# A change to a kernel

A Trainium2 kernel in raw Bass. Each change is traced through the code before it is run; then its result is given, and at the end why.

## The inputs

From the reference program:

~~~python
D_MODEL = 1024
BATCH = 1
SEQ = 1024
DEPTH = 1
HEAD_DIM = D_MODEL // 16
ATTN_HEADS = 6
ATTN_WIDTH = ATTN_HEADS * HEAD_DIM
ATTN_PATTERNS = ((128, 1), (512, 4), (2048, 16))
HEADS_PER_PATTERN = ATTN_HEADS // len(ATTN_PATTERNS)
CONV_GROUPS = 4
CONV_WIDTH = CONV_GROUPS * HEAD_DIM
CONV_TAPS = 31
LRU_HEADS = 6
LRU_WIDTH = LRU_HEADS * HEAD_DIM
LRU_CONV_TAPS = 4
LRU_C = 8.0
MIX_WIDTH = ATTN_WIDTH + CONV_WIDTH + LRU_WIDTH
D_FF = 4 * D_MODEL
RMS_EPS = 1e-6
LN_EPS = 1e-5
Q0 = 0
K0 = Q0 + ATTN_WIDTH
V0 = K0 + ATTN_WIDTH
CA0 = V0 + ATTN_WIDTH
CG0 = CA0 + CONV_WIDTH
LG0 = CG0 + CONV_WIDTH
LX0 = LG0 + LRU_WIDTH
IN_COLS = LX0 + LRU_WIDTH
DEPTH_2 = 2
N_META = 16
POOL_WIDTH = D_MODEL // 2
POOL_WINDOWS = (2, 4, 8, 16)
POOL_GROUPS = len(POOL_WINDOWS)
POOL_GROUP_DIM = POOL_WIDTH // POOL_GROUPS
N_HEADS = 8
QK_NOPE_DIM = 64
QK_ROPE_DIM = 32
QK_HEAD_DIM = QK_NOPE_DIM + QK_ROPE_DIM
V_HEAD_DIM = 64
MLA_WIDTH = N_HEADS * V_HEAD_DIM
KV_LORA_RANK = 256
def setup_inputs(seed=0):
    out = dict(first_inputs(seed))
    for name, value in second_inputs(seed + 1).items():
        if name != "x":
            out[name + "_2"] = value
    return out
def setup_inputs(seed=0):
    import zlib
    import numpy as np
    out = dict(_drawn_inputs(seed))
    spreads = {}
    factors = {'norm1_g': 5.015,
     'conv_dw_b': 4.877,
     'conv_ln_g': 7.251,
     'conv_ln_b': 8.0,
     'lru_ba': 8.0,
     'lru_bx': 8.0,
     'norm2_g': 3.235,
     'final_g': 2.85,
     'meta_tokens_2': 4.621,
     'norm_gain_2': 8.0,
     'pool_scale_2': 8.0,
     'q_a_norm_gain_2': 8.0,
     'kv_a_norm_gain_2': 8.0,
     'w_q_b_2': 2.707,
     'q_norm_gain_2': 8.0,
     'k_norm_gain_2': 8.0}
    for name, (base, spread) in spreads.items():
        noise = np.random.default_rng([zlib.crc32(name.encode()), seed]).standard_normal(out[name].shape)
        drawn = base * np.exp(spread * noise) if base else spread * noise
        out[name] = __import__('jax').numpy.asarray(drawn.astype(out[name].dtype))
    for name, factor in factors.items():
        out[name] = (out[name] * factor).astype(out[name].dtype)
    return out
~~~

## The kernel

This version passes the check below. Parts that the changes do not touch are left out, as marked.

~~~python
from contextlib import ExitStack
import numpy as np
import concourse.bass as bass
from concourse import mybir
F32 = mybir.dt.float32
F32R = mybir.dt.float32r
I32 = mybir.dt.int32
ALU = mybir.AluOpType
ACT = mybir.ActivationFunctionType
AX = mybir.AxisListType.X
P = 128
DM = 1024
KC = DM // P
T1 = 1024
META = 16
T2 = T1 + META
TP = 1044
TB = -(-TP // P)
# ... lines 19 to 24 stand in the diff
ATTN_HEADS, HD = 6, 64
PATTERNS = ((128, 1), (512, 4), (2048, 16))
CONV_TAPS, LRU_TAPS = 31, 4
DFF = 4096
FG = 4
GROUPS = DFF // P // FG
MH, NOPE, ROPE, VD = 8, 64, 32, 64
# ... lines 32 to 34 left out
UW = 1024
PARAM_COLS = {}
def _columns():
    at = 0
# ... lines 39 to 43 left out
        PARAM_COLS[name] = at
        at += n
    return at
NPARAM = _columns()
# ... lines 48 to 76 left out
    def step(self, k=1):
        self.n += k
    def value(self, back=0):
        n = self.n - back
        return n if self.reg is None else self.reg * self.per + n
    def wait(self, eng, back=0):
        if self.reg is None and self.n - back <= 0:
            return
        eng.wait_ge(self.sem, self.value(back))
class Loop:
    def __init__(self, reg, times, counts):
        self.times, self.counts = times, counts
        for c, per in counts:
            c.reg, c.per, c.start = reg, per, c.n
    def end(self):
        for c, per in self.counts:
            assert c.n - c.start == per, (c.sem, c.n - c.start, per)
            c.reg, c.n = None, c.start + per * self.times
UNITS_Z = 19
Z_BEFORE = 10
# ... lines 97 to 100 left out
def build(nc, xT, metaT, pos, params, consts, bands, lru_w, wstream, outT):
    with ExitStack() as ctx:
        def sem(name):
            return ctx.enter_context(nc.semaphore(name))
        start = -(-nc.sbuf_base // 64) * 64
        at = [start]
        def place(name, cols, dt=F32, offset=None):
# ... lines 108 to 113 left out
        X_, _ = place("residual", KC * TP)
# ... lines 115 to 119 left out
        C_, _ = place("shape_consts", NCONST)
        V_, _ = place("params", NPARAM)
        S_, _ = place("small", 64)
# ... lines 123 to 127 left out
        X, Ah, Al = chunks(X_, KC, TP), chunks(Ah_, KC, TP), chunks(Al_, KC, TP)
        Wraw, Wh, Wl = chunks(Wraw_, 2, UW), chunks(Wh_, 2, UW), chunks(Wl_, 2, UW)
        R, F, G = chunks(R_, NR, RW), chunks(F_, 8, RW), chunks(G_, 8, RW)
        ident, ones = C_[:, 0:128], C_[:, 128:256]
        ones96 = C_[:, 256:384]
        def param(name, i=0, rows=slice(0, P)):
            c = PARAM_COLS[name] + i
            return V_[rows, c:c + 1]
        PRING = 6
        QP = 3 * P
# ... lines 138 to 170 left out
        ENDS = [max(n for n in range(NB) if BLOCKS[n][0] == pc) for pc in range(NQP)]
# ... lines 172 to 201 left out
        acc = ctx.enter_context(nc.psum_tensor("acc", [P, 2, 3, 512], F32))
        aux = ctx.enter_context(nc.psum_tensor("aux", [P, 2, 512], F32))
        acc_q, acc_n = acc[:, 0, 0, :], acc[:, 0, 2, :]
        acc_s, acc_r = (acc[:, 1, 0, :], acc[:, 1, 1, :]), (acc[:, 0, 1, :], acc[:, 1, 2, :])
        spill_x = nc.dram_tensor("spill_x", (P, KC * TP), F32, kind="Internal").ap()
        spill_m = nc.dram_tensor("spill_m", (P, KC * TP), F32, kind="Internal").ap()
        spill_t = nc.dram_tensor("spill_t", (P, TP), F32, kind="Internal").ap()
        spill_g = nc.dram_tensor("spill_g", (P, KC * TP), F32, kind="Internal").ap()
        sems = {}
        for name in tuple(f"x_in{j}" for j in range(KC)) + tuple(f"reload{j}" for j in range(KC)) + (
# ... lines 212 to 225 left out
            "rough_ready", "rough_max", "max_ready", "max_turned", "max_row",
# ... lines 227 to 238 stand in the diff
                ("norm", 1, 0, 3), ("norm", 1, 3, 8), ("norm", 2, 0, 8)),
# ... lines 240 to 243 left out
        def acc_view(s, pieces, rows=slice(0, P)):
# ... lines 245 to 281 left out
                    pool.wait_ge(sems["unit_done"], n - 1)
# ... lines 283 to 289 left out
                        pool.wait_ge(sems["unit_done"], i * 2 + (s - 1))
# ... lines 291 to 313 left out
        def _(pe):
# ... lines 315 to 320 left out
            def take(s):
                free[s].wait(pe)
                free[s].step()
            def take_aux(s):
                aux_free[s].wait(pe)
                aux_free[s].step()
# ... lines 327 to 354 left out
            def wide_two(pieces, arrive, ws):
                for s in range(2):
                    unit.step()
                    unit_hi.step()
                    take(s)
                for k in range(KC):
                    pe.wait_ge(arrive[0], arrive[1] + k + 1)
                    for s in range(2):
                        if k == 0:
                            pe.wait_ge(unit.sem, unit.value(1 - s))
                        ins = chunk_products(s, ws[s], 0, k, k, P, Ah, Al, pieces, k == 0, k == KC - 1)
                        if k == KC - 1:
                            ins.then_inc(sems["unit_done"], 1)
# ... lines 368 to 383 left out
                        ins.then_inc(sems["unit_done"], 1)
            def wide_last(ks, ws):
                for s, i in led_pair():
# ... lines 387 to 391 left out
                    if i == KC - 1:
                        ins.then_inc(sems["unit_done"], 1)
                    elif s == 1:
                        ins.then_inc(sems["a_used"], 1)
            def next_unit():
                unit.step()
                unit_hi.step()
                pe.wait_ge(unit_hi.sem, unit_hi.value())
            def await_low():
                pe.wait_ge(unit.sem, unit.value())
# ... lines 402 to 462 stand in the diff
                pe.wait_ge(sems["sum_ready"], c["sum_ready"].value())
                n, w = pieces
                for p in range(n):
                    ins = nc.tensor.matmul(acc[:, s, p, 0:w], ones, squares[:, p * w:p * w + w],
                                           start=True, stop=True)
                ins.then_inc(ready[s], 1)
# ... lines 469 to 471 left out
            wide_two(PIECES1, (sems["a_ready"], a0), (0, 1))
            with pe.Fori(0, Z_BEFORE // 2 - 1) as i:
                loop = Loop(i, Z_BEFORE // 2 - 1, [(unit, 2), (unit_hi, 2), (free[0], 1), (free[1], 1)])
# ... lines 475 to 518 left out
            for g in range(3):
# ... lines 520 to 526 left out
                for j in range(2):
                    for b in range(2):
                        scores(g, j, b)
                    for b in range(2):
# ... lines 531 to 554 left out
                        ins.then_inc(ready[b], 1)
                        c["to_pe"].step()
                        pe.wait_ge(sems["to_pe"], c["to_pe"].value())
                        take_aux(0)
                        nc.tensor.matmul(aux[64 * j:64 * j + 64, 0, :], ones[:, 0:64], DG[:, 0:512],
                                         start=True, stop=True).then_inc(aux_ready[0], 1)
# ... lines 561 to 572 stand in the diff
                        if j == 0 and s == 0:
                            c["f_ready"].step(FG)
# ... lines 575 to 587 stand in the diff
                u = [ws0]
# ... lines 589 to 602 stand in the diff
                    c["f_ready"].step()
                    pe.wait_ge(sems["f_ready"], c["f_ready"].value())
                    matrix(j % 2, w, j * 128, [j], P, G, G[:, 4:8, :], PIECES2, None,
                           None if j < 3 else sems["unit_done"])
# ... lines 607 to 616 left out
                               None if s == 0 else sems["unit_done"])
# ... lines 618 to 639 left out
                            pe.wait_ge(sems["a_ready"], a_count + j + 1)
# ... lines 641 to 654 left out
                            pe.wait_ge(sems["a_ready"], a_count + j + 3)
# ... lines 656 to 819 left out
                for j in range(4):
                    next_unit()
                    w = ws()
                    for s in range(2):
                        if j == 0 and s == 0:
                            c["f_ready"].step(4)
                        matrix(s, w, s * 512, range(4), P, Fy[0], Fy[1], PIECES2,
                               c["f_ready"] if j == 0 and s == 0 else None,
                               None if s == 0 else sems["unit_done"])
                wide_led(PIECES2, (sems["a_ready"], a_count), (ws(), ws()))
                for j in range(2, KC - 2):
                    wide(j % 2, ws(), PIECES2)
                if l == LAYERS - 1:
# ... lines 833 to 839 stand in the diff
        def _(act):
            c = counts()
            free = (c["free0"], c["free1"])
            ready = (c["ready0"], c["ready1"])
            aux_free = (c["aux_free0"], c["aux_free1"])
            aux_ready = (c["aux_ready0"], c["aux_ready1"])
            unit = c["unit_done"]
            def do(ins, name="act_step"):
                ins.then_inc(sems[name], 1)
                c[name].step()
            def after(name="act_step"):
                c[name].wait(act)
            def await_unit(s):
                unit.step()
                act.wait_ge(unit.sem, unit.value())
            def await_ready(s):
                ready[s].step()
                act.wait_ge(ready[s].sem, ready[s].value())
            def release(ins, s):
                do(ins, f"free{s}")
            def copy(out, in_, scale=1.0):
                return nc.scalar.activation(out, in_, ACT.Copy, scale=scale)
# ... lines 862 to 869 left out
            def norm_scale(width, pieces, s, rs, dim, n):
                await_ready(s)
                release(nc.scalar.activation(cut(rs, pieces), acc_view(s, pieces), ACT.Ln,
                                             scale=1.0 / dim, bias=eps_col(1e-6, P)), s)
                after(f"free{s}")
                do(nc.scalar.activation(rs[:, 0:width], rs[:, 0:width], ACT.Exp, scale=-0.5), "rs_ready")
            def norm_stats(src, n, width, pieces, s, slots, rs, dim, eps, arrive):
                for j in range(n):
# ... lines 878 to 893 stand in the diff
                                c["piece_free"].step()
# ... lines 895 to 916 stand in the diff
            for j in range(KC):
                act.dma_start(X[:, j, META:T2], xT[P * j:P * j + P, :]).then_inc(sems[f"x_in{j}"], 16)
# ... lines 919 to 921 left out
            act.wait_ge(sems["to_act"], c["to_act"].value())
# ... lines 923 to 930 left out
            def recurrent_gates(j):
                if j:
                    c["to_act"].step()
                    act.wait_ge(sems["to_act"], c["to_act"].value())
                await_ready(0)
                release(nc.scalar.activation(cut(X[:, 0, :], PIECES1), acc_view(0, PIECES1), ACT.Sigmoid,
                                             bias=param("lbx", j)), 0)
# ... lines 938 to 943 left out
                act.wait_ge(sems["to_act"], c["to_act"].value())
# ... lines 945 to 948 left out
                act.wait_ge(sems["to_act"], c["to_act"].value())
# ... lines 950 to 997 left out
                act.wait_ge(sems["to_act"], c["to_act"].value())
                do(nc.scalar.activation(R[:, 2 + j, 0:T1], X[:, 2 + j, 0:T1], ACT.Sigmoid), "to_dve")
            log_and_exp()
            act.wait_ge(sems["a_ready"], 8 + 3)
# ... lines 1002 to 1015 left out
                        act.wait_ge(sems["to_act"], c["to_act"].value())
# ... lines 1017 to 1047 left out
            act.wait_ge(sems["to_act"], c["to_act"].value())
# ... lines 1049 to 1053 left out
            act.wait_ge(sems["to_act"], c["to_act"].value())
# ... lines 1055 to 1062 left out
            for j in range(KC - 2):
                updated(j % 2)
                square(X[:, j, META:T2], j, [t[:, 0:T1] for t in SQ])
                if j == 4:
                    c["to_act"].step()
                    act.wait_ge(sems["to_act"], c["to_act"].value())
                    do(nc.scalar.activation(R[:, 16, 0:TP], R[:, 16, 0:TP], ACT.Sin))
                    after()
                    rot = slice(ROPE, 2 * ROPE)
                    do(nc.scalar.activation(R[rot, 16, 0:TP], R[rot, 17, 0:TP], ACT.Sin,
                                            scale=param("sign", 0, rot)))
# ... lines 1074 to 1123 stand in the diff
                                            ACT.Sigmoid), "to_dve")
# ... lines 1125 to 1291 left out
                for j in range(4):
                    unit.step()
# ... lines 1294 to 1300 stand in the diff
                if last:
                    for j in range(KC):
                        updated(j % 2)
                        act.dma_start(outT[P * j:P * j + P, :], X[:, j, META:T2]).then_inc(sems["stored"], 16)
                    act.wait_ge(sems["stored"], 16 * KC)
        @block.vector
        def _(dve):
            c = counts()
            free = (c["free0"], c["free1"])
            ready = (c["ready0"], c["ready1"])
            aux_free = (c["aux_free0"], c["aux_free1"])
# ... lines 1312 to 1314 left out
            def do(ins, name="dve_step"):
                ins.then_inc(sems[name], 1)
                c[name].step()
                c[name].wait(dve)
            def await_unit():
                unit.step()
                dve.wait_ge(unit.sem, unit.value())
            def await_ready(s):
                ready[s].step()
                dve.wait_ge(ready[s].sem, ready[s].value())
            def await_free(s):
                free[s].step()
                free[s].wait(dve)
            def from_act():
                c["to_dve"].step()
                dve.wait_ge(sems["to_dve"], c["to_dve"].value())
# ... lines 1331 to 1371 stand in the diff
            def add_square(j, n, slots, cols, last="sum_ready"):
                c["sq_ready"].step()
                if j == 0:
                    return
                dve.wait_ge(sems["sq_ready"], c["sq_ready"].value())
                total = slots[0][:, cols]
                do(vec.tensor_tensor(total, total, slots[1 + j % 2][:, cols], ALU.add),
                   last if j == n - 1 else "sq_free" if j <= n - 3 else "dve_step")
            def normalise(n, src, gain, rs, y, width):
                c["rs_ready"].step()
                dve.wait_ge(sems["rs_ready"], c["rs_ready"].value())
                for j in range(n):
                    do(vec.scalar_tensor_tensor(y[:, 0:width], src(j), param(gain, j), rs[:, 0:width],
                                                ALU.mult, ALU.mult))
# ... lines 1386 to 1391 stand in the diff
            from_act()
            do(vec.tensor_tensor(S_[:, 9:12], S_[:, 9:12], S_[:, 6:9], ALU.add))
            do(vec.tensor_scalar_mul(S_[:, 9:12], S_[:, 9:12], 8.0))
# ... lines 1395 to 1438 left out
                do(vec.tensor_scalar(X[:, 1, full], X[:, 7, full], S_[:, 9 + j:10 + j], None, ALU.mult), "to_act")
# ... lines 1440 to 1476 left out
            dve.wait_ge(sems["rs_ready"], c["rs_ready"].value())
# ... lines 1478 to 1558 left out
            do(vec.tensor_tensor(top, top, R[:, 5, full], ALU.add), "to_act")
# ... lines 1560 to 1564 left out
            def add_to_residual(j, s, pieces, c0, width):
                x = X[:, j, c0:c0 + width].rearrange("p (a b) -> p a b", a=pieces[0])
                do(vec.tensor_tensor(x, acc_view(s, pieces), x, ALU.add), f"free{s}")
# ... lines 1568 to 1588 left out
                do(vec.tensor_scalar(cs, ang, pi, -pi, ALU.min, ALU.max), "to_act")
            dve.wait_ge(sems["xre_in"], 16)
            for j in range(KC - 2):
                await_unit()
# ... lines 1593 to 1599 left out
# ... lines 1600 to 1614 stand in the diff
                    else:
# ... lines 1616 to 1646 stand in the diff
                    u = R[:, g, :]
                    bufs = (X_[:, 4 * TP:4 * TP + 1060], X_[:, 6 * TP:6 * TP + 1060])
                    cur, first = u, 0
# ... lines 1650 to 1694 left out
                dve.wait_ge(sems["t_in"], 16 * (l + 1))
# ... lines 1696 to 1715 left out
                    dve.wait_ge(sems["rs_ready"], c["rs_ready"].value())
# ... lines 1717 to 1735 left out
                do(vec.tensor_copy(S_[:, 40:41], S_[:, 60:61]), "to_act")
# ... lines 1737 to 1848 left out
                do(vec.tensor_copy(S_[:, 40:41], S_[:, 60:61]), "to_act")
                for j in range(2, 4):
                    split(X[:, j, :], Fy[0][:, j, wide], Fy[1][:, j, wide], "f_ready")
                do(vec.tensor_copy(S_[:, 40:41], S_[:, 60:61]), "to_act")
# ... lines 1853 to 1862 left out
                    do(vec.tensor_tensor(y, y, X[:, j, :], ALU.add), "to_act")
# ... lines 1864 to 1882 left out
        at = 0
# ... lines 1884 to 1894 left out
    cols = [cg, cg + P, ca, ca + P] + [lx + P * j for j in range(3)] + [lg + P * j for j in range(3)]
# ... lines 1896 to 1902 left out
    up, down = rows(w["w_up"][0]), rows(w["w_down"][0])
# ... lines 1904 to 2009 left out
~~~

## The check

Each version is built for the chip and then run in the instruction-level simulator with its race detector on. The run must end, and the outputs must be finite and agree with the reference within bounds. A version can fail by a data race, a semaphore race, a deadlock, NaN or inf, wrong values, a read of memory that it has not written, or a refusal by the build. The simulator fills memory that was never written with NaN and refuses most reads of bytes that still belong to an earlier tile. The race detector takes semaphore waits and drains, with what follows from them, as order. Queue order serves between TensorE's matmuls and transposes, except in the row-tile case below; on another engine it does not order a compute instruction's write after an earlier compute instruction's read, whatever the distance. It also counts as data races, when nothing orders them, two engines on one PSUM bank and 32-partition quadrant, reads included; two matmuls from different row tiles of one tiling mode into one bank and quadrant; and two Pool instructions in which different Q7 cores both read or both write the same 16 partitions, the cores being counted from each operand's start partition. A wait on an engine's compute instruction covers its earlier compute instructions. Most reads of SBUF or PSUM bytes last written under another tensor's name are refused, padding included.

## Change 1, to the kernel above

~~~diff
--- before.py
+++ after.py
@@ -19,6 +19,13 @@
 LAYERS = 2
 PIECES1 = (2, 512)
 PIECES2 = (3, 348)
+CUTS1 = (META, META + 512, T2)
+CUTS2 = (0, 348, 696, TP)
+CUTS_MID = (META, 348, 696, T2)
+def own_columns(p, cuts):
+    off = META if cuts == CUTS1 else 0
+    return cuts[p] - off, cuts[p + 1] - off
+EPS = 1e-6
 RW = 1060
 NR = 19
 NEG = -1e30
@@ -227,12 +234,16 @@
             "s_ready", "p_in",
             "piece_done", "piece_free", "piece_squared", "piece_total", "piece_summed", "piece_scale",
             "piece_y", "piece_hi", "piece_lo",
+            "gain_squared", "gain_root", "meta_squared", "meta_summed", "meta_scale", "weighed", "plain",
+            "weighed_free", "plain_free", "x1_squared", "x1_total", "x1_summed", "x1_scale", "x1_done",
             "pv_done", "pv_ready0", "pv_ready1", "inv_ready", "inv_used", "av_free0", "av_free1",
         ):
             sems[name] = sem(name)
         block = ctx.enter_context(nc.Block())
         SQ = (R[:, 8, :], R[:, 9, :], R[:, 12, :])
         SQL = ((R[:, 6, :], R[:, 3, :], R[:, 2, :]), (R[:, 7, :], R[:, 1, :], R[:, 0, :]))
+        SPILL_ORDER = (2, 4, 5, 6, 7, 0, 1, 3)
+        SPILLED = (16 * KC, 16 * KC + 16)
         NORM_ORDER = {
             2: (("add", 0), ("norm", 0, 0, 4), ("add", 1), ("norm", 0, 4, 6), ("norm", 0, 6, 8), ("norm", 1, 0, 8)),
             3: (("add", 0), ("norm", 0, 0, 3), ("add", 1), ("norm", 0, 3, 5), ("norm", 0, 5, 8), ("add", 2),
@@ -402,61 +413,106 @@
             def wide(s, ws, pieces, arrive=None, ks=range(KC), m=P):
                 next_unit()
                 matrix(s, ws, 0, ks, m, Ah, Al, pieces, arrive, sems["unit_done"])
-            def sum_piece(p, w):
+            def sum_piece(p, cuts):
+                a, b = own_columns(p, cuts)
                 c["piece_total"].step()
                 pe.wait_ge(sems["piece_total"], c["piece_total"].value())
                 if p >= 2:
                     pe.wait_ge(sems["piece_scale"], c["piece_total"].value() - 2)
-                nc.tensor.matmul(aux[:, p % 2, 0:w], ones, R[:, 8, p * w:p * w + w], start=True,
+                nc.tensor.matmul(aux[:, p % 2, 0:b - a], ones, R[:, 8, a:b], start=True,
                                  stop=True).then_inc(sems["piece_summed"], 1)
-            def piece_products(s, ws, p, w, k, first, end):
-                for t, (wt, x) in enumerate(((Wh, Ah), (Wh, Al), (Wl, Ah))):
+            def piece_products(s, ws, p, w, k, first, end, parts=(0, 1, 2)):
+                pairs = ((Wh, Ah), (Wh, Al), (Wl, Ah))
+                for t in parts:
+                    wt, x = pairs[t]
                     ins = nc.tensor.matmul(acc[:, s, p, 0:w], wt[:, ws, k * P:k * P + P],
                                            x[:, k, p * w:p * w + w], start=(first and t == 0), stop=(end and t == 2))
                 return ins
-            def close_two(ws, pieces):
+            def close_two(ws, pieces, cuts):
                 n, w = pieces
                 for p in range(n):
                     for s in range(2):
                         if p == 0:
                             next_unit()
+                            take(s)
+                            for k in range(KC):
+                                piece_products(s, ws[s], p, w, k, k == 0, False, (0, 1))
                             await_low()
+                            for k in range(KC):
+                                ins = piece_products(s, ws[s], p, w, k, False, k == KC - 1, (2,))
+                            ins.then_inc(sems["piece_done"], 1)
+                        else:
+                            for k in range(KC):
+                                ins = piece_products(s, ws[s], p, w, k, k == 0, k == KC - 1)
+                                if k == KC - 1:
+                                    ins.then_inc(sems["piece_done" if p < n - 1 else "unit_done"], 1)
+                                if s == 0 and k == 4:
+                                    sum_piece(p - 1, cuts)
+            def close_down(ws, cuts):
+                n = len(cuts) - 1
+                next_unit()
+                await_low()
+                pairs = ((Wh, F), (Wh, F[:, 4:8, :]), (Wl, F))
+                for p in range(n):
+                    a, b = cuts[p] - META, cuts[p + 1] - META
+                    for s in range(2):
+                        if p == 0:
                             take(s)
-                        for k in range(KC):
-                            ins = piece_products(s, ws[s], p, w, k, k == 0, k == KC - 1)
-                            if k == KC - 1:
-                                ins.then_inc(sems["piece_done" if p < n - 1 else "unit_done"], 1)
-                            if p and s == 0 and k == 4:
-                                sum_piece(p - 1, w)
-            def open_two(ws, pieces):
+                        for k in range(FG):
+                            for t, (wt, x) in enumerate(pairs):
+                                ins = nc.tensor.matmul(acc[:, s, p, 0:b - a],
+                                                       wt[:, ws, s * 512 + k * P:s * 512 + k * P + P], x[:, k, a:b],
+                                                       start=(k == 0 and t == 0), stop=(k == FG - 1 and t == 2))
+                            if k == FG - 1:
+                                if p < n - 1:
+                                    ins.then_inc(sems["piece_done"], 1)
+                                else:
+                                    ins.then_inc(ready[0] if s == 0 else sems["unit_done"], 1)
+                            if p and s == 1 and k == 1:
+                                sum_piece(p - 1, cuts)
+            def open_two(ws, pieces, cuts):
                 n, w = pieces
                 lo0 = c["piece_lo"].n
                 free0 = c["piece_free"].n
                 c["piece_lo"].step(n * KC)
                 c["piece_free"].step(2 * (n - 1))
-                for p in range(n):
-                    ahead = 4 if p == 0 else 0
-                    at = 0
-                    for j in range(KC + ahead):
-                        for s, k in ((0, j), (1, j - ahead)):
-                            if not 0 <= k < KC:
-                                continue
+                ahead = 4
+                def begin(p, s):
+                    if p < n - 1:
+                        pe.wait_ge(sems["piece_free"], free0 + 2 * p + s + 1)
+                    else:
+                        take(s)
+                def arrived(p, k):
+                    pe.wait_ge(sems["piece_lo"], lo0 + KC * p + k + 1)
+                next_unit()
+                begin(0, 0)
+                for k in range(ahead):
+                    arrived(0, k)
+                    piece_products(0, ws[0], 0, w, k, k == 0, False, (0, 1))
+                await_low()
+                for k in range(ahead):
+                    piece_products(0, ws[0], 0, w, k, False, False, (2,))
+                sum_piece(n - 1, cuts)
+                next_unit()
+                begin(0, 1)
+                for k in range(KC):
+                    if k + ahead < KC:
+                        arrived(0, k + ahead)
+                        piece_products(0, ws[0], 0, w, k + ahead, False, k + ahead == KC - 1)
+                    piece_products(1, ws[1], 0, w, k, k == 0, False, (0, 1))
+                await_low()
+                for k in range(KC):
+                    piece_products(1, ws[1], 0, w, k, False, k == KC - 1, (2,))
+                for p in range(1, n):
+                    for k in range(KC):
+                        for s in range(2):
                             if k == 0:
-                                if p == 0:
-                                    next_unit()
-                                    await_low()
-                                if p < n - 1:
-                                    pe.wait_ge(sems["piece_free"], free0 + 2 * p + s + 1)
-                                else:
-                                    take(s)
+                                begin(p, s)
                             if s == 0:
-                                pe.wait_ge(sems["piece_lo"], lo0 + KC * p + k + 1)
+                                arrived(p, k)
                             ins = piece_products(s, ws[s], p, w, k, k == 0, k == KC - 1)
                             if p == n - 1 and k == KC - 1:
                                 ins.then_inc(sems["unit_done"], 1)
-                            at += 1
-                            if p == 0 and at == 8:
-                                sum_piece(n - 1, w)
             def norm_sum(s, pieces, squares):
                 take(s)
                 c["sum_ready"].step()
@@ -561,12 +617,19 @@
             wide_two(PIECES1, (sems["a_ready"], 8), (1, 0))
             for j in range(2, KC - 2):
                 wide(j % 2, (j + 1) % 2, PIECES1)
-            close_two((1, 0), PIECES1)
-            open_two((1, 0), PIECES1)
-            def expand_group(first):
+            close_two((1, 0), PIECES1, CUTS1)
+            open_two((1, 0), PIECES1, CUTS1)
+            def expand_group(first=False, last=False):
                 for j in range(2 if first else 0, FG):
                     wide(j % 2, (j + 1) % 2, PIECES1)
-                for j in range(4):
+                if last:
+                    pe.wait_ge(sems["meta_squared"], 1)
+                    take_aux(1)
+                    for t in range(KC):
+                        ins = nc.tensor.matmul(aux[:, 1, 0:META], ones, R[:, 17, META * t:META * t + META],
+                                               start=(t == 0), stop=(t == KC - 1))
+                    ins.then_inc(sems["meta_summed"], 1)
+                for j in range(3 if last else 4):
                     next_unit()
                     ws = (j + 1) % 2
                     for s in range(2):
@@ -575,13 +638,15 @@
                         matrix(s, ws, s * 512, range(4), P, F, F[:, 4:8, :], PIECES1,
                                c["f_ready"] if j == 0 and s == 0 else None,
                                None if s == 0 else sems["unit_done"])
-            expand_group(True)
-            with pe.Fori(0, GROUPS - 1) as i:
-                loop = Loop(i, GROUPS - 1, [(unit, FG + 4), (unit_hi, FG + 4), (free[0], FG // 2 + 4),
+            expand_group(first=True)
+            with pe.Fori(0, GROUPS - 2) as i:
+                loop = Loop(i, GROUPS - 2, [(unit, FG + 4), (unit_hi, FG + 4), (free[0], FG // 2 + 4),
                                             (free[1], FG // 2 + 4), (c["f_ready"], FG)])
-                expand_group(False)
+                expand_group()
                 loop.end()
-            norm_sum(0, PIECES1, R[:, 8, :])
+            expand_group(last=True)
+            aux_free[1].wait(pe)
+            close_down(0, CUTS_MID)
             a_count = 16
             ws0 = N_UNITS1 % 2
             for l in range(LAYERS):
@@ -589,14 +654,17 @@
                 def ws():
                     u[0] ^= 1
                     return u[0] ^ 1
-                if l == 0:
-                    norm_sum(0, PIECES2, R[:, 8, :])
-                    wide_two(PIECES2, (sems["a_ready"], a_count), (ws(), ws()))
-                    a_count += 8
-                else:
-                    open_two((ws(), ws()), PIECES2)
+                open_two((ws(), ws()), PIECES2, CUTS_MID if l == 0 else CUTS2)
                 for j in range(2, 8):
                     wide(j % 2, ws(), PIECES2)
+                    if l == 0 and j == 2:
+                        pe.wait_ge(sems["x1_total"], 1)
+                        pe.wait_ge(sems["piece_scale"], c["piece_total"].value())
+                        for p in range(2):
+                            take_aux(p)
+                            ins = nc.tensor.matmul(aux[:, p, :], ones, R[:, 16, CUTS1[p]:CUTS1[p + 1]],
+                                                   start=True, stop=True)
+                        ins.then_inc(sems["x1_summed"], 1)
                 next_unit()
                 w = ws()
                 for j in range(4):
@@ -833,7 +901,7 @@
                     for j in range(KC - 2, KC):
                         wide(j % 2, ws(), PIECES2)
                 else:
-                    close_two((ws(), ws()), PIECES2)
+                    close_two((ws(), ws()), PIECES2, CUTS2)
                 a_count += 8
                 ws0 = u[0]
         @block.scalar
@@ -878,16 +946,20 @@
                     arrive(j)
                     square(src(j), j, [t[:, 0:width] for t in slots])
                 norm_scale(width, pieces, s, rs, dim, n)
-            def norm_pieces(x0, pieces):
-                n, w = pieces
+            def norm_pieces(cuts, root=None):
+                n = len(cuts) - 1
+                if root is None:
+                    unit.step(2)
+                else:
+                    unit.step()
+                    ready[0].step()
                 for s in range(2):
-                    unit.step()
                     free[s].step()
                 sq = (R[:, 9, :], R[:, 12, :])
                 y = (R[:, 11, :], R[:, 18, :])
                 for at, step in enumerate(NORM_ORDER[n]):
                     p = step[1]
-                    cols = slice(p * w, p * w + w)
+                    cols, own = slice(cuts[p], cuts[p + 1]), slice(*own_columns(p, cuts))
                     if step[0] == "add":
                         for s in range(2):
                             if p < n - 1:
@@ -895,22 +967,24 @@
                                 c["piece_free"].wait(act)
                             else:
                                 free[s].wait(act)
-                            do(nc.scalar.activation(sq[s][:, cols], X[:, KC - 2 + s, x0 + p * w:x0 + p * w + w],
-                                                    ACT.Square), "piece_squared")
+                            do(nc.scalar.activation(sq[s][:, own], X[:, KC - 2 + s, cols], ACT.Square,
+                                                    scale=1.0 if root is None else root(KC - 2 + s)),
+                               "piece_squared")
                     else:
                         for j in range(step[2], step[3]):
                             c["piece_y"].step()
                             act.wait_ge(sems["piece_y"], c["piece_y"].value())
-                            do(copy(Ah[:, j, cols], y[j % 2][:, cols]), "piece_hi")
+                            do(copy(Ah[:, j, own], y[j % 2][:, own]), "piece_hi")
                     if at in NORM_SCALE_AFTER[n]:
                         p = NORM_SCALE_AFTER[n].index(at)
-                        cols = slice(p * w, p * w + w)
+                        own = slice(*own_columns(p, cuts))
                         c["piece_summed"].step()
                         act.wait_ge(sems["piece_summed"], c["piece_summed"].value())
-                        do(nc.scalar.activation(R[:, 10, cols], aux[:, p % 2, 0:w], ACT.Ln, scale=1.0 / DM,
-                                                bias=eps_col(1e-6, P)))
+                        do(nc.scalar.activation(R[:, 10, own], aux[:, p % 2, 0:cuts[p + 1] - cuts[p]], ACT.Ln,
+                                                scale=1.0 / DM,
+                                                bias=eps_col(EPS, P) if root is None else S_[:, 59:60]))
                         after()
-                        do(nc.scalar.activation(R[:, 10, cols], R[:, 10, cols], ACT.Exp, scale=-0.5), "piece_scale")
+                        do(nc.scalar.activation(R[:, 10, own], R[:, 10, own], ACT.Exp, scale=-0.5), "piece_scale")
             def eps_col(eps, rows):
                 col = 60 if eps == 1e-6 else 61
                 return S_[0:rows, col:col + 1]
@@ -1074,50 +1148,93 @@
                     after()
                     act.dma_start(spill_t, R[:, 16, 0:TP]).then_inc(sems["t_spilled"], 16)
                     log_and_exp()
-            norm_pieces(META, PIECES1)
+            norm_pieces(CUTS1)
             act.dma_start(X[:, :, 0:META], metaT.rearrange("(c p) t -> p c t", p=P)).then_inc(sems["meta_in"], 16)
-            with act.Fori(0, GROUPS) as i:
-                loop = Loop(i, GROUPS, [(unit, FG + 4), (free[0], FG // 2 + 4), (free[1], FG // 2 + 4),
-                                        (ready[0], 4)])
+            def rectify():
                 for j in range(FG):
                     s = j % 2
                     await_unit(s)
                     release(nc.scalar.activation(cut(R[:, 12 + j, :], PIECES1), acc_view(s, PIECES1),
                                                  ACT.Relu), s)
+            with act.Fori(0, GROUPS - 1) as i:
+                loop = Loop(i, GROUPS - 1, [(unit, FG + 4), (free[0], FG // 2 + 4), (free[1], FG // 2 + 4),
+                                            (ready[0], 4)])
+                rectify()
                 unit.step(4)
                 ready[0].step(4)
                 free[0].step(4)
                 free[1].step(4)
                 loop.end()
-            def both_free():
-                for s in range(2):
-                    free[s].wait(act)
+            act.wait_ge(sems["meta_in"], 16)
+            act.wait_ge(sems["gain_squared"], 1)
             log_and_exp()
-            both_free()
-            norm_stats(lambda j: X[:, j, META:T2], KC, T1, PIECES1, 0, SQ, R[:, 10, :],
-                       DM, 1e-6, lambda j: None)
+            do(nc.scalar.activation(S_[:, 0:8], S_[:, 0:8], ACT.Ln, bias=eps_col(EPS, P)))
+            after()
+            do(nc.scalar.activation(S_[:, 0:8], S_[:, 0:8], ACT.Exp, scale=0.5), "gain_root")
+            do(nc.scalar.activation(R[:, 17, 0:KC * META].rearrange("p (c t) -> p c t", c=KC), X[:, :, 0:META],
+                                    ACT.Square), "meta_squared")
+            rectify()
+            act.wait_ge(sems["meta_summed"], 1)
+            do(nc.scalar.activation(R[:, 17, 128:128 + META], aux[:, 1, 0:META], ACT.Ln, scale=1.0 / DM,
+                                    bias=eps_col(EPS, P)), "aux_free1")
+            c["aux_free1"].wait(act)
+            do(nc.scalar.activation(R[:, 17, 128:128 + META], R[:, 17, 128:128 + META], ACT.Exp, scale=-0.5),
+               "meta_scale")
+            def gain_root(j):
+                return S_[:, j:j + 1]
+            mid = slice(META, T2)
+            act.wait_ge(sems["gain_root"], 1)
+            for j in range(KC - 2):
+                s = j % 2
+                if s:
+                    unit.step()
+                else:
+                    ready[0].step()
+                free[s].step()
+                free[s].wait(act)
+                if j > 2:
+                    act.wait_ge(sems["weighed_free"], j - 2)
+                do(nc.scalar.activation((R[:, 8, mid], R[:, 9, mid], R[:, 12, mid])[0 if j == 0 else 1 + j % 2],
+                                        X[:, j, mid], ACT.Square, scale=gain_root(j)), "weighed")
+                if j > 2:
+                    act.wait_ge(sems["plain_free"], j - 2)
+                do(nc.scalar.activation((R[:, 16, mid], R[:, 13, mid], R[:, 14, mid])[0 if j == 0 else 1 + j % 2],
+                                        X[:, j, mid], ACT.Square), "plain")
             def by_signal(j):
                 c["to_act"].step()
                 act.wait_ge(sems["to_act"], c["to_act"].value())
             for l in range(LAYERS):
                 last = l == LAYERS - 1
                 if l == 0:
-                    act.wait_ge(sems["meta_in"], 16)
-                    norm_stats(lambda j: X[:, j, :], KC, TP, PIECES2, 0, SQ, R[:, 10, :],
-                               DM, 1e-6, by_signal)
+                    norm_pieces(CUTS_MID, gain_root)
+                    for s in range(2):
+                        do(nc.scalar.activation(R[:, 13 + s, mid], X[:, KC - 2 + s, mid], ACT.Square), "x1_squared")
                 else:
                     for j in range(KC - 2):
                         updated(j % 2)
                         square(X[:, j, :], j, [t[:, 0:TP] for t in SQ])
-                    norm_pieces(0, PIECES2)
-                act.dma_start(spill_x, X_[:]).then_inc(sems["spilled"], 16)
+                    norm_pieces(CUTS2)
+                    act.dma_start(spill_x, X_[:]).then_inc(sems["spilled"], 16)
                 act.wait_ge(sems["t_spilled"], 16)
-                act.dma_start(R[:, 17, 0:TP], spill_t).then_inc(sems["t_in"], 16)
+                def residual_scale():
+                    act.wait_ge(sems["x1_summed"], 1)
+                    for p in range(2):
+                        do(nc.scalar.activation(R[:, 13, CUTS1[p]:CUTS1[p + 1]], aux[:, p, :], ACT.Ln,
+                                                scale=1.0 / DM, bias=eps_col(EPS, P)), f"aux_free{p}")
+                    c["aux_free1"].wait(act)
+                    do(nc.scalar.activation(R[:, 13, mid], R[:, 13, mid], ACT.Exp, scale=-0.5), "x1_scale")
                 for j in range(4):
                     await_unit(j % 2)
                     if j == 0:
                         by_signal(0)
                     release(copy(cut(R[:, j, 16:], PIECES2), acc_view(j % 2, PIECES2)), j % 2)
+                    if l == 0 and j == 1:
+                        residual_scale()
+                if l == 0:
+                    for i, j in enumerate(SPILL_ORDER):
+                        act.wait_ge(sems["x1_done"], i + 1)
+                        act.dma_start(spill_x[:, TP * j:TP * j + TP], X[:, j, :]).then_inc(sems["spilled"], 16)
+                act.dma_start(R[:, 17, 0:TP], spill_t).then_inc(sems["t_in"], 16)
                 for j in range(4):
                     await_unit(j % 2)
                     do(nc.scalar.activation(cut(R[:, 4 + j, :], PIECES2), acc_view(j % 2, PIECES2),
@@ -1294,7 +1411,7 @@
                     ready[0].step()
                     free[0].step()
                     free[1].step()
-                act.wait_ge(sems["spilled"], 16 * (l + 1))
+                act.wait_ge(sems["spilled"], SPILLED[l])
                 for j in range(KC):
                     by_signal(0)
                     reload(X[:, j, :], spill_x, j)
@@ -1331,41 +1448,42 @@
             def split(src, hi, lo, name):
                 do(vec.tensor_copy(hi, src))
                 do(vec.tensor_tensor(lo, src, hi.bitcast(F32), ALU.subtract), name)
-            def norm_pieces(x0, pieces, gain):
-                n, w = pieces
+            def norm_pieces(cuts, gain, down=False):
+                n = len(cuts) - 1
                 sq, total = (R[:, 9, :], R[:, 12, :]), R[:, 8, :]
                 y = (R[:, 11, :], R[:, 18, :])
-                scaled = [0]
                 for step in NORM_ORDER[n]:
                     p = step[1]
-                    cols = slice(p * w, p * w + w)
+                    cols, own = slice(cuts[p], cuts[p + 1]), slice(*own_columns(p, cuts))
                     if step[0] == "add":
                         for s in range(2):
-                            x = X[:, KC - 2 + s, x0 + p * w:x0 + p * w + w]
+                            x = X[:, KC - 2 + s, cols]
                             if p < n - 1:
                                 c["piece_done"].step()
                                 dve.wait_ge(sems["piece_done"], c["piece_done"].value())
+                            elif down and s == 0:
+                                await_ready(0)
                             else:
                                 await_unit()
-                            do(vec.tensor_tensor(x, acc[:, s, p, 0:w], x, ALU.add),
+                            do(vec.tensor_tensor(x, acc[:, s, p, 0:cuts[p + 1] - cuts[p]], x, ALU.add),
                                "piece_free" if p < n - 1 else f"free{s}")
                         for s in range(2):
                             c["piece_squared"].step()
                             dve.wait_ge(sems["piece_squared"], c["piece_squared"].value())
-                            do(vec.tensor_tensor(total[:, cols], total[:, cols], sq[s][:, cols], ALU.add),
+                            do(vec.tensor_tensor(total[:, own], total[:, own], sq[s][:, own], ALU.add),
                                "piece_total" if s else "dve_step")
                         continue
                     def low(j):
                         c["piece_hi"].step()
                         dve.wait_ge(sems["piece_hi"], c["piece_hi"].value())
-                        do(vec.tensor_tensor(Al[:, j, cols], y[j % 2][:, cols], Ah[:, j, cols].bitcast(F32),
+                        do(vec.tensor_tensor(Al[:, j, own], y[j % 2][:, own], Ah[:, j, own].bitcast(F32),
                                              ALU.subtract), "piece_lo")
                     if step[2] == 0:
                         c["piece_scale"].step()
                         dve.wait_ge(sems["piece_scale"], c["piece_scale"].value())
                     for j in range(step[2], step[3]):
-                        do(vec.scalar_tensor_tensor(y[j % 2][:, cols], X[:, j, x0 + p * w:x0 + p * w + w],
-                                                    param(gain, j), R[:, 10, cols], ALU.mult, ALU.mult), "piece_y")
+                        do(vec.scalar_tensor_tensor(y[j % 2][:, own], X[:, j, cols], gain(j), R[:, 10, own],
+                                                    ALU.mult, ALU.mult), "piece_y")
                         if j > step[2]:
                             low(j - 1)
                     low(step[3] - 1)
@@ -1386,6 +1504,7 @@
                     split(y[:, 0:width], Ah[:, j, 0:width], Al[:, j, 0:width], "a_ready")
             dve.wait_ge(sems["consts_in"], 32)
             do(vec.memset(S_[:, 0:62], 1e-6))
+            do(vec.memset(S_[:, 59:60], EPS * EPS))
             do(vec.memset(S_[:, 61:62], 1e-5), "to_act")
             do(vec.tensor_scalar(S_[:, 9:12], V_[:, PARAM_COLS["lam"]:PARAM_COLS["lam"] + 3], -1.0, 0.0,
                                  ALU.mult, ALU.max))
@@ -1600,15 +1719,18 @@
                 if j == 3:
                     sine_arguments()
             add_square(KC - 3, KC - 2, SQ, full, "dve_step")
-            norm_pieces(META, PIECES1, "norm2")
-            with dve.Fori(0, GROUPS) as i:
-                loop = Loop(i, GROUPS, [(unit, FG + 4), (free[0], FG // 2 + 4), (free[1], FG // 2 + 4),
-                                        (ready[0], 4), (c["f_ready"], FG), (c["dve_step"], 2 * FG)])
+            norm_pieces(CUTS1, lambda j: param("norm2", j))
+            do(vec.memset(X[:, :, T2:TP], 0.0))
+            def square_group():
                 for j in range(FG):
                     unit.step()
                     await_free(j % 2)
                     do(vec.tensor_tensor(R[:, 11, full], R[:, 12 + j, full], R[:, 12 + j, full], ALU.mult))
                     split(R[:, 11, full], F[:, j, full], F[:, 4 + j, full], "f_ready")
+            with dve.Fori(0, GROUPS - 1) as i:
+                loop = Loop(i, GROUPS - 1, [(unit, FG + 4), (free[0], FG // 2 + 4), (free[1], FG // 2 + 4),
+                                            (ready[0], 4), (c["f_ready"], FG), (c["dve_step"], 2 * FG)])
+                square_group()
                 for j in range(KC):
                     if j % 2:
                         await_unit()
@@ -1616,31 +1738,55 @@
                         await_ready(0)
                     add_to_residual(j, j % 2, PIECES1, META, T1)
                 loop.end()
-            ready[0].step()
-            free[0].step()
-            do(vec.memset(X[:, :, T2:TP], 0.0))
+            final, first = PARAM_COLS["final"], PARAM_COLS["n2_0"]
+            do(vec.tensor_tensor(S_[:, 8:16], V_[:, final:final + 8], V_[:, first:first + 8], ALU.mult))
+            do(vec.tensor_tensor(S_[:, 0:8], V_[:, final:final + 8], V_[:, final:final + 8], ALU.mult),
+               "gain_squared")
+            square_group()
+            dve.wait_ge(sems["meta_in"], 16)
+            dve.wait_ge(sems["meta_scale"], 1)
+            meta = R[:, 17, 256:256 + KC * META].rearrange("p (c t) -> p c t", c=KC)
+            do(vec.tensor_tensor(meta, X[:, :, 0:META], R[:, 17, 128:128 + META].unsqueeze(1).to_broadcast([P, KC, META]),
+                                 ALU.mult))
             for j in range(KC):
-                add_square(j, KC, SQ, full)
-            c["rs_ready"].step()
-            dve.wait_ge(sems["rs_ready"], c["rs_ready"].value())
-            for j in range(KC):
-                do(vec.scalar_tensor_tensor(X[:, j, META:T2], X[:, j, META:T2], param("final", j),
-                                            R[:, 10, full], ALU.mult, ALU.mult), "to_act")
-                if j:
-                    add_square(j - 1, KC, SQ, slice(0, TP))
-            add_square(KC - 1, KC, SQ, slice(0, TP))
+                do(vec.tensor_scalar(meta[:, j, :], meta[:, j, :], param("n2_0", j), None, ALU.mult))
+            do(vec.tensor_copy(Ah[:, :, 0:META], meta))
+            do(vec.tensor_tensor(Al[:, :, 0:META], meta, Ah[:, :, 0:META].bitcast(F32), ALU.subtract))
+            for t in (Ah, Al):
+                do(vec.tensor_copy(t[:, :, T2:TP], X[:, :, T2:TP]))
+            mid = slice(META, T2)
+            totals = ((R[:, 8, mid], R[:, 9, mid], R[:, 12, mid], "weighed"),
+                      (R[:, 16, mid], R[:, 13, mid], R[:, 14, mid], "plain"))
+            for j in range(KC - 2):
+                if j % 2:
+                    await_unit()
+                else:
+                    await_ready(0)
+                add_to_residual(j, j % 2, PIECES1, META, T1)
+                if j > 1:
+                    for slots in totals:
+                        dve.wait_ge(sems[slots[3]], j)
+                        do(vec.tensor_tensor(slots[0], slots[0], slots[1 + (j - 1) % 2], ALU.add), slots[3] + "_free")
+            for slots in totals:
+                dve.wait_ge(sems[slots[3]], KC - 2)
+                do(vec.tensor_tensor(slots[0], slots[0], slots[1 + (KC - 3) % 2], ALU.add), slots[3] + "_free")
             wide = slice(0, TP)
-            dve.wait_ge(sems["meta_in"], 16)
             for l in range(LAYERS):
                 last = l == LAYERS - 1
                 if l == 0:
-                    ready[0].step()
-                    free[0].step()
-                    normalise(KC, lambda j: X[:, j, :], f"n2_{l}", R[:, 10, :], R[:, 11, :], TP)
+                    norm_pieces(CUTS_MID, lambda j: S_[:, 8 + j:9 + j], down=True)
+                    for s in range(2):
+                        dve.wait_ge(sems["x1_squared"], s + 1)
+                        do(vec.tensor_tensor(R[:, 16, mid], R[:, 16, mid], R[:, 13 + s, mid], ALU.add),
+                           "x1_total" if s else "dve_step")
+                    dve.wait_ge(sems["x1_scale"], 1)
+                    for j in SPILL_ORDER:
+                        do(vec.scalar_tensor_tensor(X[:, j, mid], X[:, j, mid], param("final", j), R[:, 13, mid],
+                                                    ALU.mult, ALU.mult), "x1_done")
                 else:
-                    norm_pieces(0, PIECES2, f"n2_{l}")
+                    norm_pieces(CUTS2, lambda j: param(f"n2_{l}", j))
                 do(vec.memset(R[:, 0:4, 0:16], 0.0), "to_act")
-                dve.wait_ge(sems["spilled"], 16 * (l + 1))
+                dve.wait_ge(sems["spilled"], SPILLED[l])
                 for g in range(4):
                     unit.step()
                     await_free(g % 2)
~~~

### Trace

1. The hunks, in the diff's order.
 - Constants: `CUTS1`, `CUTS2`, `CUTS_MID`, `own_columns`, `EPS`.
 - Semaphores: the `gain_*`, `meta_*`, `weighed*`, `plain*` and `x1_*` names. Also `SPILL_ORDER` and `SPILLED`.
 - TensorE helpers: `sum_piece` by cuts, `piece_products` with `parts`, a split `close_two`, a new `close_down`, and a reordered `open_two`.
 - TensorE body: the group loop is 6 trips between a first and a last group, the last ending in `close_down`. A meta sum goes into `aux[:, 1]`, and the x1 sums go into both aux banks after unit j = 2.
 - ScalarE: `norm_pieces` by cuts with a root. New squares go to R rows 8, 9, 12 and 16, 13, 14. There is a gain root in `S_[:, 0:8]`, `residual_scale`, and the `spill_x` DMAs per chunk.
 - VectorE: the matching `norm_pieces`, gain products in `S_[:, 0:16]`, meta columns of Ah/Al, totals, and the x1 product after `x1_scale`. The old final normalisation goes, with its eight `to_act` signals.

2. Does the algebra hold? With g the final gain, the two norms combine to x·g·n2 / sqrt(mean(x²g²) + EPS·(mean(x²) + EPS)). That is mean(x²(g² + EPS)) + EPS². The root is exp(0.5·ln(g² + EPS)), and `S_[:, 59:60]` holds EPS², written after the wide memset and before `to_act`. The values agree.

3. Group count: GROUPS = 4096/128/4 = 8. TensorE runs 1 + 6 + 1. ScalarE and VectorE run 7 in a loop and one outside. The last group on TensorE has four up units, three down units and `close_down`, eight in all. Free counts are 2 + 3 + 1 = 6 per side, matching `FG // 2 + 4`.

4. `close_down`: widths are 332, 348 and 344, each within one 512-column bank, and the F columns run 0..332, 332..680 and 680..1024. Its last pieces raise `ready[0]` for s = 0 and `unit_done` for s = 1. VectorE does `await_ready(0)` and then `await_unit()`. `piece_done` rises four times and is awaited four times. `piece_total` goes from 2 to 5; for p = 2 the wait is `piece_scale >= 3`, so aux bank 0 has been read. This balances.

5. Are the meta columns of Ah and Al overwritten under a running matmul? The copy to `Ah[:, :, 0:META]` follows `square_group`, whose last `await_free` needs ScalarE's release of up unit 3, which itself waited for that unit. TensorE's reads of Ah are therefore over. The copied padding is `X[:, :, T2:TP]`, set to zero before the loop. No fault here.

6. The new rows for squares. R12, R13 and R14 held rectified units. ScalarE reaches them after `free[s].wait(act)` on a down unit, which VectorE releases after its last `square_group` reads. R8 and R9 belong to the finished first `norm_pieces`. These are ordered.

7. Row 16 has a different past. ScalarE computes sines there and issues `act.dma_start(spill_t, R[:, 16, 0:TP]).then_inc(sems["t_spilled"], 16)`. The DMA reads columns 0..1044 of R16. The first new writer is the j = 0 trip of the new loop: index 0 of `(R[:, 16, mid], R[:, 13, mid], R[:, 14, mid])` selects `R[:, 16, mid]`, columns 16..1040, with `ACT.Square`, signalling `plain`. Does anything prove the DMA's read finished first?

8. The waits on ScalarE between the two, all printed, are those inside `norm_pieces(CUTS1)`, the `await_unit` in `rectify`, `meta_in >= 16`, `gain_squared >= 1`, the `after()` behind the `ACT.Ln` on `S_[:, 0:8]`, `meta_summed`, `aux_free1`, `gain_root` and `free[s]`. None is `t_spilled`. `meta_in` belongs to another DMA. The Trainium skill's page on DMA bandwidth and descriptors says that completion is not FIFO per issuing engine, and that the full increment of a DMA's own semaphore is what tells that it has finished. So `meta_in` proves nothing about `spill_t`.

9. The printed `act.wait_ge(sems["t_spilled"], 16)` stands after `norm_pieces(CUTS_MID, gain_root)`, behind all six plain squares. VectorE also rewrites R16 through `totals` before it. No printed line of the other engines between the two awaits `t_spilled`; some of their lines are left out, but the signals ScalarE awaits there come from printed code without that wait. The old code put its squares in `SQ` (R8, R9, R12) and left R16 alone until after the wait. The suspicion stands: the read of R16 by the DMA and the write by ScalarE are unordered, and the detector goes by waits, so a DMA that in practice ends early does not help.

10. The x1 part. ScalarE at unit j = 0 does `by_signal(0)`, and only after releasing j = 1 calls `residual_scale`, which raises `x1_scale`. VectorE for l = 0 does `dve.wait_ge(sems["x1_scale"], 1)`, then eight products, and only then `do(vec.memset(R[:, 0:4, 0:16], 0.0), "to_act")`. Could ScalarE's `to_act` be met by an earlier signal?

11. The old code had eight `to_act` signals and eight `by_signal` waits just before, each guarding a square of a freshly normalised chunk. A surplus there would have let ScalarE square chunk j before VectorE wrote it, a race in a version that passes. The diff removes eight on both sides and adds none. The memset is therefore the signal awaited: ScalarE waits for VectorE's memset, and VectorE waits for ScalarE's `x1_scale`. This is a cycle, reached after the second norm.

12. Remaining places. The x1 sums wait for `x1_total`, for the last `piece_scale`, and for both aux banks. `SPILLED` is 128 and then 144, fitting eight DMAs and one. The `t_in` load into R17 comes after the meta use of that row. No other fault was found.

13. Weighing. Two faults stand. The write to R16 under the unawaited `spill_t` DMA comes at the first down unit of the last group, on every schedule as far as ordering goes. The cycle over `to_act` and `x1_scale` comes later, after the second norm, so a detector that works as the run proceeds should meet the race first. If races were reported only for runs that end, the cycle would show instead. The forecast is a data race on R row 16.

Verdict before the run: it fails with a data race (chance of passing: 4 in 100).

### Result

The version deadlocked.

~~~text
DeadlockException: Deadlock detected!
simulate(): machine quiescent with 58 timeline(s) still parked — deadlock:
  core 0 I-139: parked on SemWait { wait: SyncWait { sync_type: semaphore, id: 125, ant_name: Some("unit_done"), wait_mode: sem_ge_reg, wait_value: None, wait_reg: Some("Pool_tmp_123") }, receive_overhead_ns: 35 }
  core 0 I-17087: parked on SemWait { wait: SyncWait { sync_type: semaphore, id: 145, ant_name: Some("to_act"), wait_mode: sem_ge_imm, wait_value: Some(27), wait_reg: None }, receive_overhead_ns: 8 }
  core 0 I-20733: parked on SemWait { wait: SyncWait { sync_type: semaphore, id: 204, ant_name: Some("x1_scale"), wait_mode: sem_ge_imm, wait_value: Some(1), wait_reg: None }, receive_overhead_ns: 7 }
[cut]
~~~

## Trying a fix

Steps 10 and 11 found it: I-17087 is ScalarE's `by_signal(0)` (`to_act` 27), I-20733 VectorE's `x1_scale` 1. The printed list is cut. The memset must signal before that wait. The separate suspicion of steps 7 to 9 needs `t_spilled` before R16 is rewritten.

~~~diff
--- before.py
+++ after.py
@@ -1185,4 +1185,5 @@
             mid = slice(META, T2)
             act.wait_ge(sems["gain_root"], 1)
+            act.wait_ge(sems["t_spilled"], 16)
             for j in range(KC - 2):
                 s = j % 2
@@ -1780,4 +1781,5 @@
                         do(vec.tensor_tensor(R[:, 16, mid], R[:, 16, mid], R[:, 13 + s, mid], ALU.add),
                            "x1_total" if s else "dve_step")
+                    do(vec.memset(R[:, 0:4, 0:16], 0.0), "to_act")
                     dve.wait_ge(sems["x1_scale"], 1)
                     for j in SPILL_ORDER:
@@ -1786,5 +1788,5 @@
                 else:
                     norm_pieces(CUTS2, lambda j: param(f"n2_{l}", j))
-                do(vec.memset(R[:, 0:4, 0:16], 0.0), "to_act")
+                    do(vec.memset(R[:, 0:4, 0:16], 0.0), "to_act")
                 dve.wait_ge(sems["spilled"], SPILLED[l])
                 for g in range(4):
~~~

VectorE now raises `to_act` before it needs `x1_scale`, so ScalarE can release units 0 and 1, TensorE can finish unit 2 and raise `x1_summed`, and the scale follows. Each layer keeps one signal. The second wait orders the R16 read before its rewrite and depends on a DMA already issued. Left-out uses of `aux_free` could still hide a miscounted wait, a smaller risk. Chance of passing: 77 in 100.

The patched version passed the check.

The run confirms that signalling from the memset before the `x1_scale` wait ends the deadlock; the patched version was not run on a chip. The early `t_spilled` wait was not tested alone, and "needs `t_spilled`" is false by the printed lines: the wait for `meta_in` already orders the DMA's read of R16 before the squares, as told below. The early wait has no part in ending the deadlock. If it stays, the later `act.wait_ge(sems["t_spilled"], 16)` is redundant.

## Why change 1 failed

The deciding rule comes from the code: each engine runs its stream in order, so an increment behind a blocked wait is never issued. Before the change, VectorE reached the memset without needing anything that ScalarE raised behind the matching `by_signal(0)`.

A chip would hang too: the cycle consists of plain semaphore waits, and the Trainium skill's page on debugging hangs names an unsatisfiable set of waits as a cause.

The trace in hindsight. Steps 10 and 11 found the cycle exactly. Step 13 went wrong by placing the suspected R16 race above it. The cycle holds on every schedule, whereas the race depended on no ordering existing anywhere.

Step 9's suspicion is not borne out. The deadlocked run had passed the plain squares when it stopped, and it ended with a deadlock, not a race report. A detector that reports as the run proceeds, as step 13 assumed, would have met the race first. The patched version waits for `t_spilled` early, so its pass cannot show that this wait was needed. Steps 8, 9 and 13 were wrong to call the read and the write unordered. ScalarE issues the `metaT` DMA after the `spill_t` DMA, and awaits `meta_in >= 16` before the plain squares. Within one ring, a later packet's write comes after an earlier packet's read. As the code writes them, both DMAs have 128 partitions as their slowest dimension, and by the Trainium skill's page on DMA bandwidth and descriptors each then runs on all 16 engines. The full count of `meta_in` therefore shows that `spill_t` has finished reading R16 on every one of them.

Step 8's "all printed" was false. After the DMA is issued at j = 4, the j = 5 trip still calls `updated` and `square`, and `log_and_exp` also runs; the bodies of all three are left out. Step 9's claim that the awaited signals come from printed code was unsupported too: TensorE's `next_unit` waits on `unit_hi`, whose producer is left out. Nor do the printed lines establish that the old code left R16 alone until the wait. The counts in steps 3, 4 and 12 hold.

To carry over. When a change inserts a wait for another engine ahead of an existing signal, check whether that engine can reach its increment without that signal. A cycle proved from printed waits ranks above a race that rests on an ordering not seen.
